# A change to a kernel

A Trainium2 kernel in Tile. Each change is traced through the code before it is run; then its result is given, and at the end why.

## The inputs

From the reference program:

~~~python
D_MODEL = 2048
BATCH = 1
SEQ = 256
DEPTH = 1
NSA_HEADS = 8
NSA_GROUPS = 2
NSA_HPG = NSA_HEADS // NSA_GROUPS
NSA_HD = 128
CMP_LEN = 32
CMP_STRIDE = 16
CMP_HID = 256
SLC_LEN = 64
SLC_TOPK = 16
WINDOW = 512
Q_BLOCK = 128
ML_HEADS = 4
ML_DQK = 128
ML_DV = 256
ML_CHUNK = 64
ML_CONV = 4
D_FF = 5632
FFN_CONV = 3
ALPHA = (2 * DEPTH) ** 0.25
BETA = (8 * DEPTH) ** -0.25
LN_EPS = 1e-5
NEG_INF = -1e30
IN_SIZES = (NSA_HEADS * NSA_HD, 3 * 2 * NSA_GROUPS * NSA_HD, 3 * NSA_HEADS,
            2 * ML_HEADS * ML_DQK, ML_HEADS * ML_DV, 2 * ML_HEADS, ML_HEADS * ML_DV, 2 * D_MODEL)
IN_COLS = (NSA_HEADS * NSA_HD + 3 * 2 * NSA_GROUPS * NSA_HD + 3 * NSA_HEADS
           + 2 * ML_HEADS * ML_DQK + ML_HEADS * ML_DV + 2 * ML_HEADS + ML_HEADS * ML_DV + 2 * D_MODEL)
kernel_name = "nsa_mlstm_convffn_hybrid"
_drawn_inputs = setup_inputs
def setup_inputs(seed: int = 0) -> dict:
    key = jax.random.key(seed)
    ks = jax.random.split(key, 24)
    def nrm(k, shape, scale):
        return jax.random.normal(k, shape, jnp.float32) * scale
    d = D_MODEL
    ml_qk_w = 2 * ML_HEADS * ML_DQK
    f_bias = jnp.linspace(3.0, 6.0, ML_HEADS)[None, :] + nrm(ks[9], (DEPTH, ML_HEADS), 0.1)
    i_bias = nrm(ks[10], (DEPTH, ML_HEADS), 0.1)
    return {
        "x": nrm(ks[0], (BATCH, SEQ, d), 1.0),
        "c": nrm(ks[1], (BATCH, d), 1.0),
        "w_ada": nrm(ks[2], (DEPTH, d, 6 * d), d ** -0.5),
        "b_ada": nrm(ks[3], (DEPTH, 6 * d), 0.01),
        "w_in": nrm(ks[4], (DEPTH, d, IN_COLS), d ** -0.5),
        "cmp_pe": nrm(ks[5], (DEPTH, 2, CMP_LEN, NSA_HD), 0.02),
        "cmp_w1": nrm(ks[6], (DEPTH, 2, CMP_LEN * NSA_HD, CMP_HID), (CMP_LEN * NSA_HD) ** -0.5),
        "cmp_w2": nrm(ks[7], (DEPTH, 2, CMP_HID, NSA_HD), CMP_HID ** -0.5),
        "ml_conv_w": nrm(ks[8], (DEPTH, ML_CONV, ml_qk_w), ML_CONV ** -0.5),
        "ml_conv_b": nrm(ks[11], (DEPTH, ml_qk_w), 0.01),
        "ml_gate_b": jnp.concatenate([i_bias, f_bias], axis=-1),
        "ml_norm_g": 1.0 + nrm(ks[12], (DEPTH, ML_HEADS * ML_DV), 0.02),
        "w_br_nsa": nrm(ks[13], (DEPTH, NSA_HEADS * NSA_HD, d), (NSA_HEADS * NSA_HD) ** -0.5),
        "w_br_ml": nrm(ks[14], (DEPTH, ML_HEADS * ML_DV, d), (ML_HEADS * ML_DV) ** -0.5),
        "w_o": nrm(ks[15], (DEPTH, d, d), BETA * d ** -0.5),
        "w_up": nrm(ks[16], (DEPTH, d, 2 * D_FF), d ** -0.5),
        "ffn_conv_w": nrm(ks[17], (DEPTH, FFN_CONV, D_FF), FFN_CONV ** -0.5),
        "ffn_conv_b": nrm(ks[18], (DEPTH, D_FF), 0.01),
        "w_down": nrm(ks[19], (DEPTH, D_FF, d), BETA * D_FF ** -0.5),
        "ln_g": 1.0 + nrm(ks[20], (DEPTH, 2, d), 0.02),
        "ln_b": nrm(ks[21], (DEPTH, 2, d), 0.01),
    }
def setup_inputs(seed=0):
    import zlib
    import numpy as np
    out = dict(_drawn_inputs(seed))
    spreads = {}
    factors = {'b_ada': 6.782,
     'cmp_pe': 198.59,
     'ml_conv_b': 23.334,
     'ml_norm_g': 92.963,
     'ffn_conv_b': 22.893,
     'ln_b': 3.865}
    for name, (base, spread) in spreads.items():
        noise = np.random.default_rng([zlib.crc32(name.encode()), seed]).standard_normal(out[name].shape)
        drawn = base * np.exp(spread * noise) if base else spread * noise
        out[name] = __import__('jax').numpy.asarray(drawn.astype(out[name].dtype))
    for name, factor in factors.items():
        out[name] = (out[name] * factor).astype(out[name].dtype)
    return out
~~~

## The kernel

This version passes the check below. Parts that the changes do not touch are left out, as marked.

~~~python
from contextlib import ExitStack
import concourse.bass as bass
import concourse.tile as tile
from concourse import mybir
from concourse._compat import with_exitstack
F32 = mybir.dt.float32
F32R = mybir.dt.float32r
AF = mybir.ActivationFunctionType
ALU = mybir.AluOpType
AX = mybir.AxisListType
PSUM = bass.MemoryType.PSUM
P = 128
S = 256
D = 2048
KD = D // P
H, G, HPG, HD = 8, 2, 4, 128
NCMP = 15
CMP_LEN, CMP_STRIDE = 32, 16
MH, MDV = 4, 256
DFF = 5632
KF = DFF // P
ALPHA = 2 ** 0.25
EPS = 1e-5
NEG = -1e30
# ... lines 25 to 34 stand in the diff
    nc = tc.nc
    dbg = dbg or {}
    def dump(name, ap):
        if name in dbg:
            nc.sync.dma_start(dbg[name], ap)
    p0 = ctx.enter_context(tc.tile_pool(name="p0", bufs=1))
    wp = ctx.enter_context(tc.tile_pool(name="wp", bufs=1))
    psm = ctx.enter_context(tc.tile_pool(name="psm", bufs=4, space=PSUM))
    psa = ctx.enter_context(tc.tile_pool(name="psa", bufs=4, space=PSUM))
    cst = p0.tile([P, C_N], F32, name="cst")
    prm = p0.tile([P, R_N], F32, name="prm")
    nc.sync.dma_start(prm, d["prm"])
    nc.sync.dma_start(cst, d["cst"])
# ... lines 48 to 53 stand in the diff
    def t2(shape, name, dt=F32):
        return p0.tile(shape, dt, name=name, tag="t2", bufs=7)
    def bank(pool, name, dt=F32):
# ... lines 57 to 73 stand in the diff
        mm(ps, a, xt[:, k, 1, :], False, False)
        mm(ps, b, xt[:, k, 0, :], False, stop)
    def mm_a(ps, xt, k, t, wh, wl, start, stop):
        xh, xl = xt[:, k, 0, t * P:(t + 1) * P], xt[:, k, 1, t * P:(t + 1) * P]
        mm(ps, xh, wh, start, False)
        mm(ps, xh, wl, False, False)
        mm(ps, xl, wh, False, stop)
    def rstd(var, out_ap, n, nm):
# ... lines 82 to 90 left out
    cs = p0.tile([P, KD], F32, name="cs")
    nc.scalar.activation(cs, prm[:, R_C:R_C + KD], AF.Silu)
    modc = p0.tile([P, 6, KD], F32, name="modc")
    def ada_partial(u):
        acc = [p0.tile([P, 512], F32, name="acc%d" % i, tag="acc%d" % i) for i in range(2)]
        for i in range(8):
            t = load(d["w_ada"][u * 8 + i])
            for j in range(2):
                sc = cs[:, 2 * i + j:2 * i + j + 1]
                w = t[:, j * 512:(j + 1) * 512]
                if i == 0:
                    nc.vector.tensor_scalar(acc[j], w, sc, None, op0=ALU.mult)
                else:
                    nc.vector.scalar_tensor_tensor(acc[j], w, sc, acc[j], op0=ALU.mult, op1=ALU.add)
# ... lines 105 to 119 stand in the diff
                                 prm[:, R_BADA + c0:R_BADA + c0 + 2])
        nc.vector.tensor_scalar(modc[:, m_sc, 2 * p:2 * p + 2], modc[:, m_sc, 2 * p:2 * p + 2],
                                1.0, None, op0=ALU.add)
        yield
    def ada_rows(u, dst, col, c):
        for r in ada_partial(u):
            if r is None:
                yield
        acc = r
        bt = t2([P, 512], "badar")
        nc.sync.dma_start(bt, d["b_ada"][0:1, col:col + 512].to_broadcast([P, 512]))
        ps = bank(psa, "ps_adar")
        for j in range(2):
            mm(ps, ones, acc[j], j == 0, j == 1)
        nc.vector.tensor_add(dst[:, c * 512:(c + 1) * 512], ps, bt)
        yield
    def run_all(g):
        for _ in g:
            pass
# ... lines 139 to 146 stand in the diff
                self.credit -= 1
                try:
                    next(self.q[0])
                except StopIteration:
                    self.q.pop(0)
                    self.credit += 1
        def drain(self):
            while self.q:
                run_all(self.q.pop(0))
            self.credit = 0.0
    tk = Ticker()
    gst = ExitStack()
    pg = gst.enter_context(tc.tile_pool(name="pg", bufs=1))
    hT = p0.tile([P, KD, 2, S], F32R, name="hT", tag="hT")
# ... lines 161 to 172 stand in the diff
        rstd(mv[:, 1:2], mv[:, 2:3], 1, nm)
# ... lines 174 to 181 stand in the diff
            for t in range(2):
# ... lines 183 to 197 stand in the diff
    identr = pa.tile([P, P], F32R, name="identr")
    maskr = pa.tile([P, P], F32R, name="maskr")
    nc.vector.tensor_copy(identr, ident)
    nc.vector.tensor_copy(maskr, msk)
# ... lines 202 to 209 stand in the diff
        if i < 4:
            return KT[:, i - 2].rearrange("p t w k -> p w t k"), "kt"
        if i < 8:
# ... lines 213 to 228 stand in the diff
                    ps = bank(psm, "ps_b")
                for k in range(kn):
                    mm_b(ps[:, (b % 2) * S:(b % 2 + 1) * S], wh, wl, bb * kn + k, hT, k0 + k,
                         k == 0, k == kn - 1)
                if b % 2 == 1:
                    dst, kind = dest_b(b // 2)
                    src = (ps.rearrange("p (w t k) -> p w t k", w=2, t=2) if kind
                           else ps.rearrange("p (a b) -> p a b", a=2))
                    if gi == 0:
# ... lines 238 to 248 stand in the diff
                        mm_a(pss[t][:, :AW], hT, k, t, wh[:, i * AW:(i + 1) * AW],
                             wl[:, i * AW:(i + 1) * AW], k == k0, k == k0 + kn - 1)
            for t in range(2):
                dst = projA[:, t, c * AW:(c + 1) * AW]
                if gi == 0:
# ... lines 254 to 338 stand in the diff
    gb = pa.tile([P, 8], F32, name="gb")
    nc.sync.dma_start(gb, d["ml_gate_b"][0:1, :].to_broadcast([P, 8]))
    gif = pa.tile([P, 2, 8], F32, name="gif")
    nc.vector.tensor_tensor(gif, projA[:, :, A_IF:A_IF + 8], gb[:, None, :].to_broadcast([P, 2, 8]),
                            op=ALU.add)
    sm = pa.tile([P, 8, 2, 4], F32, name="sm")
    lf, mn, fc, uc, mc, em, den, rr = [sm[:, i] for i in range(8)]
# ... lines 346 to 348 left out
    nc.scalar.activation(lf, lf, AF.Ln, bias=1.0)
    nc.vector.tensor_sub(lf, mn, lf)
    ps = bank(psa, "ps_F")
    mm(ps[:, 0:4], upper, lf[:, 0, :], True, True)
    mm(ps[:, 4:8], ones, lf[:, 0, :], True, False)
    mm(ps[:, 4:8], upper, lf[:, 1, :], False, True)
    nc.vector.tensor_copy(fc, ps[:, :8].rearrange("p (a b) -> p a b", a=2))
    nc.vector.tensor_sub(uc, gif[:, :, 0:4], fc)
    ps = bank(psa, "ps_uT")
    for t in range(2):
# ... lines 359 to 365 stand in the diff
        nc.tensor.transpose(ps[:, t * 4:(t + 1) * 4], mT[:, t * P:(t + 1) * P], ident[:4, :4])
# ... lines 367 to 373 stand in the diff
        for h in range(H):
            mm(ps[:, (t * H + h) * 16:(t * H + h + 1) * 16], accQ[:, h, t * P:(t + 1) * P],
               kcT[:, h // HPG, :], True, True)
    cadd = cst[:, C_CADD:C_CADD + 32].rearrange("p (t n) -> p t n", t=2)
    c01 = cst[:, C_C01:C_C01 + 32].rearrange("p (t n) -> p t n", t=2)
    nc.vector.tensor_tensor(Pc, ps[:, :256].rearrange("p (t h n) -> p t h n", t=2, h=H),
                            cadd[:, :, None, :].to_broadcast([P, 2, H, 16]), op=ALU.add)
    Pf = Pc.rearrange("p t h n -> p (t h) n")
    nc.vector.tensor_reduce(sc8[:, 0, :], Pf, axis=AX.X, op=ALU.max)
    nc.vector.tensor_tensor(Pf, Pf, sc8[:, 0, :, None].to_broadcast([P, 16, 16]), op=ALU.subtract)
    nc.scalar.activation(Pf, Pf, AF.Exp, scale=SCALE)
# ... lines 385 to 395 left out
    def nsa_probs(g, t):
        Pt = []
        l8 = pa.tile([P, 4, 2], F32, name="l8", tag="l8", bufs=2)
        nm = pa.tile([P, 4, 2], F32, name="nm", tag="nm", bufs=2)
        mr = maskr[:, None, :]
        for b in range(2 if t == 0 else 4):
# ... lines 402 to 421 left out
            if t == 0:
                for i in range(2):
                    for w in range(2):
                        nc.scalar.activation(pt[:, i, w, :], src[:, i, w, :], AF.Exp,
                                             bias=nm[:, 2 * b + i, w:w + 1], scale=SCALE,
                                             accum_out=l8[:, 2 * b + i, w:w + 1])
            else:
                for w in range(2):
                    nc.scalar.activation(pt[:, :, w, :], src[:, :, w, :], AF.Exp,
                                         bias=nm[:, b, w:w + 1], scale=SCALE,
# ... lines 432 to 441 left out
    def nsa_out(g, t, Pt):
        psy = bank(psa, "ps_y")
        first = True
        for tt in range(t + 1):
            for w in range(2):
# ... lines 447 to 454 left out
                first = False
        ps = bank(psa, "ps_cT")
        for hh in range(HPG):
            nc.tensor.transpose(ps[:16, hh * P:(hh + 1) * P], Pc[:, t, g * HPG + hh, :], ident)
        pT = t2([P, 512], "pT")
        evac(pT[:16], ps[:16])
        mm(psy, vcm[:, g, :], pT[:16], False, True)
        src = psy.rearrange("p (h k) -> p h k", h=HPG)
# ... lines 463 to 472 stand in the diff
        for c0, cn, t0 in ((0, 256, 0), (256, 128, 128)):
            mm(ps[:, c0:c0 + cn], ident[0:4, h:h + 1].to_broadcast([4, P]), nT4[:, t0:t0 + cn], True, False)
            mm(ps[:, c0:c0 + P], maskr, identr, False, True)
        W = t2([P, 384], "W%d" % h)
# ... lines 477 to 484 stand in the diff
        pn = bank(psa, "ps_n")
        pd = bank(psa, "ps_d")
        v = lambda t: projA[:, t, A_MV + h * MDV:A_MV + (h + 1) * MDV]
        mm(pn[:, 0:256], W[:, 0:P], v(0), True, True)
        mm(pn[:, 256:512], W[:, P:2 * P], v(0), True, False)
        mm(pn[:, 256:512], W[:, 2 * P:3 * P], v(1), False, True)
        mm(pd[:, 0:1], W[:, 0:P], ones[:, 0:1], True, True)
        mm(pd[:, 1:2], W[:, P:2 * P], ones[:, 0:1], True, False)
# ... lines 493 to 514 left out
    def ml_out(h):
        ps = bank(psa, "ps_yT")
        for c in range(2):
            for t in range(2):
                nc.tensor.transpose(ps[:, (2 * c + t) * P:(2 * c + t + 1) * P],
                                    num[:, h, t, c * P:(c + 1) * P], ident)
        src = ps.rearrange("p (c s) -> p c s", c=2)
        hi = y_mlT[:, 2 * h:2 * h + 2, 0, :]
        nc.scalar.copy(hi, src)
        nc.vector.tensor_sub(y_mlT[:, 2 * h:2 * h + 2, 1, :], src, hi)
    Ws = []
    for h in range(MH):
# ... lines 527 to 532 stand in the diff
    ml_norm()
# ... lines 534 to 539 stand in the diff
                for h in range(2 * g, 2 * g + 2):
                    ml_out(h)
    fill(NG0)
    dump("y_nsaT", y_nsaT.bitcast(F32))
    dump("y_mlT", y_mlT.bitcast(F32))
    ast.close()
# ... lines 546 to 553 stand in the diff
        if j < NG0:
# ... lines 555 to 616 stand in the diff
    for c in range(4):
        n2 = pm.tile([P, 2, 512], F32, name="n2", tag="n2", bufs=2)
        for t in range(2):
            nc.scalar.activation(n2[:, t, :], xz[:, t, c * 512:(c + 1) * 512], AF.Identity,
                                 bias=mv2[t][:, 1:2], scale=mv2[t][:, 2:3])
        for pp in range(2):
            ps = bank(psa, "ps_n2")
            for i in range(2):
                for t in range(2):
# ... lines 626 to 673 stand in the diff
    return a.transpose(3, 0, 2, 1, 4)
def _pack_a(w, cw):
    import numpy as np
    K, N = w.shape
    a = w.reshape(K // (2 * P), 2, P, N // cw, cw).transpose(3, 0, 2, 1, 4)
    return np.ascontiguousarray(a).reshape(N // cw * (K // (2 * P)), P, 2 * cw)
def pack(inputs):
# ... lines 681 to 685 left out
    i = np.arange(P)
    c[:, C_ID:C_ID + P] = np.eye(P)
    c[:, C_U:C_U + P] = i[:, None] <= i[None, :]
    c[:, C_ONE:C_ONE + P] = 1.0
    c[:, C_MASK:C_MASK + P] = np.where(i[None, :] > i[:, None], NEG, 0.0)
    n = np.arange(16)
    for t in range(2):
# ... lines 693 to 698 stand in the diff
    q[:, R_BADA:R_BADA + 96] = f["b_ada"][0].reshape(96, P).T
    q[:, R_CW:R_CW + 32] = f["ml_conv_w"][0].reshape(4, 8, P).transpose(2, 1, 0).reshape(P, 32)
    q[:, R_CB:R_CB + 8] = f["ml_conv_b"][0].reshape(8, P).T
    q[:, R_FW:R_FW + 3 * KF] = f["ffn_conv_w"][0].reshape(3, KF, P).transpose(2, 1, 0).reshape(P, 3 * KF)
    q[:, R_FB:R_FB + KF] = f["ffn_conv_b"][0].reshape(KF, P).T
    q[:, R_PE:R_PE + 64] = f["cmp_pe"][0].transpose(2, 0, 1).reshape(P, 64)
    r["prm"] = q
# ... lines 706 to 723 left out
    kv = lambda br, k, g: w[:, 1024 + ((br * 2 + k) * 2 + g) * P:1024 + ((br * 2 + k) * 2 + g + 1) * P]
# ... lines 725 to 730 left out
    for prs in GROUPS:
        rows = slice(prs[0] * 2 * P, (prs[-1] + 1) * 2 * P)
        kn = 2 * len(prs)
        nb = 8 // kn
        a = _pack_b(bc[rows], kn).reshape(NBLK // nb, nb, P, kn * P)
        tb.append(a.transpose(0, 2, 1, 3).reshape(NBLK // nb, P, 1024))
        ta.append(_pack_a(ac[rows], AW))
    r["w_in_b"] = np.concatenate(tb)
    r["w_in_a"] = np.concatenate(ta)
    mg = np.stack([_pack_b(w[:, 5664:7712], 8), _pack_b(w[:, 7712:], 8)], 1)
# ... lines 741 to 752 stand in the diff
    import numpy as _np
    import concourse.bacc as _bacc
    import concourse.tile as _tile
    from concourse import mybir as _mybir
    from concourse.bass_utils import run_bass_kernel_spmd as _run
    nc = _bacc.Bacc("TRN2", target_bir_lowering=False, num_devices=1)
# ... lines 759 to 768 left out
~~~

## The check

Each version is built for the chip and then run in the instruction-level simulator with its race detector on. The run must end, and the outputs must be finite and agree with the reference within bounds. A version can fail by a data race, a semaphore race, a deadlock, NaN or inf, wrong values, a read of memory that it has not written, or a refusal by the build. The simulator fills memory that was never written with NaN and refuses most reads of bytes that still belong to an earlier tile. Tile gives a tile its slot at its first write; tiles of one tag take their slots in the order in which the code first writes them, while other ready work may be reordered; a deadlock over slots is found when the kernel is built.

## Change 1, to the kernel above

~~~diff
--- before.py
+++ after.py
@@ -25,10 +25,14 @@
 SCALE = HD ** -0.5
 GROUPS = [[0], [1], [2, 3], [4, 5], [6, 7]]
 NBLK = 24
+NDOWN = 3 * 11 + 2 * 6
+WB = (5, 4, 4)
+NG0 = 6
+PE_UNITS = (0, 2, 4, 6)
 ACOLS = 2592
 AW = 432
 A_IF, A_V, A_MV, A_MO = 24, 32, 544, 1568
-C_ID, C_U, C_ONE, C_MASK, C_CADD, C_C01, C_N = 0, 128, 256, 384, 512, 544, 576
+C_ID, C_U, C_ONE, C_MASK, C_CADD, C_C01, C_SEL, C_N = 0, 128, 256, 384, 512, 544, 576, 608
 (R_C, R_BADA, R_CW, R_CB, R_FW, R_FB, R_PE, R_N) = (0, 16, 112, 144, 152, 284, 328, 392)
 @with_exitstack
 def build(ctx: ExitStack, tc: tile.TileContext, d, out, dbg=None):
@@ -48,6 +52,8 @@
     ident = cst[:, C_ID:C_ID + P]
     upper = cst[:, C_U:C_U + P]
     ones = cst[:, C_ONE:C_ONE + P]
+    sel4 = cst[:, C_SEL:C_SEL + 32]
+    qsel = cst[:, C_SEL:C_SEL + 1]
     msk = cst[:, C_MASK:C_MASK + P]
     def mm(o, lhsT, rhs, start, stop):
         nc.tensor.matmul(o, lhsT, rhs, start=start, stop=stop)
@@ -57,17 +63,23 @@
         return pool.tile([P, 512], dt, name=name, tag="b")
     def load(src):
         n = src.shape[-1]
-        t = wp.tile([P, 1024], F32, name="w", tag="w", bufs=4)
+        t = wp.tile([P, 1024], F32, name="w", tag="w", bufs=WB[0])
         nc.sync.dma_start(t[:, :n], src)
         return t
     def load_split(src):
         n = src.shape[-1]
         t = load(src)
-        wh = wp.tile([P, 1024], F32R, name="wh", tag="wh", bufs=3)
-        wl = wp.tile([P, 1024], F32R, name="wl", tag="wl", bufs=3)
+        wh = wp.tile([P, 1024], F32R, name="wh", tag="wh", bufs=WB[1])
+        wl = wp.tile([P, 1024], F32R, name="wl", tag="wl", bufs=WB[2])
         nc.scalar.copy(wh[:, :n], t[:, :n])
         nc.vector.tensor_sub(wl[:, :n], t[:, :n], wh[:, :n])
         return wh, wl
+    def split_into(t, hi, lo):
+        nc.scalar.copy(hi, t)
+        nc.vector.tensor_sub(lo, t, hi)
+    def mm_c(ps, wh, wl, i, xt, k, start, stop):
+        mm(ps, wh[:, i * P:(i + 1) * P], xt[:, k].rearrange("p a b -> p (a b)"), start, False)
+        mm(ps[:, 0:S], wl[:, i * P:(i + 1) * P], xt[:, k, 0, :], False, stop)
     def mm_b(ps, wh, wl, i, xt, k, start, stop):
         a, b = wh[:, i * P:(i + 1) * P], wl[:, i * P:(i + 1) * P]
         mm(ps, a, xt[:, k, 0, :], start, False)
@@ -105,15 +117,33 @@
             if i < 7:
                 yield
         yield acc
+    def ada_pe(u):
+        ps = bank(psa, "ps_adp")
+        for i in range(8):
+            t = load(d["w_ada"][u * 8 + i])
+            for j in range(2):
+                k = 2 * i + j
+                q = 32 * (k % 4)
+                mm(ps[q:q + 32, :], cs[:, k:k + 1].to_broadcast([P, 32]), t[:, j * 512:(j + 1) * 512],
+                   k < 4, k >= 12)
+            if i < 7:
+                yield
+        acc = t2([P, 512], "adp")
+        nc.scalar.copy(acc, ps)
+        yield acc
     def ada_cols(u, m_sh, m_sc, p):
-        for r in ada_partial(u):
+        pe = u in PE_UNITS
+        for r in (ada_pe if pe else ada_partial)(u):
             if r is None:
                 yield
         acc = r
         ps = bank(psa, "ps_ada")
         for b in range(4):
-            for j in range(2):
-                mm(ps[:, b:b + 1], acc[j][:, b * P:(b + 1) * P], ones[:, 0:1], j == 0, j == 1)
+            if pe:
+                mm(ps[:, b:b + 1], acc[:, b * P:(b + 1) * P], qsel, True, True)
+            else:
+                for j in range(2):
+                    mm(ps[:, b:b + 1], acc[j][:, b * P:(b + 1) * P], ones[:, 0:1], j == 0, j == 1)
         for i, m in ((0, m_sh), (1, m_sc)):
             c0 = m * KD + 2 * p
             nc.vector.tensor_add(modc[:, m, 2 * p:2 * p + 2], ps[:, 2 * i:2 * i + 2],
@@ -139,8 +169,8 @@
     class Ticker:
         def __init__(self):
             self.q, self.credit = [], 0.0
-        def add(self, g):
-            self.q.append(g)
+        def add(self, g, front=False):
+            self.q.insert(min(1, len(self.q)) if front else len(self.q), g)
         def tick(self, n):
             self.credit += n
             while self.credit >= 1 and self.q:
@@ -161,12 +191,18 @@
     nT = pg.tile([P, KD, S], F32, name="nT", tag="u16")
     xt = p0.tile([P, 2, D], F32, name="xt", tag="t16")
     for t in range(2):
-        nc.sync.dma_start(xt[:, t, :], d["x"][t * P:(t + 1) * P, :])
+        for c in (0, 1024):
+            nc.sync.dma_start(xt[:, t, c:c + 1024], d["x"][t * P:(t + 1) * P, c:c + 1024])
+    first_units = [(p, ada_cols(p, 0, 1, p)) for p in GROUPS[0]]
+    for _, g_ in first_units:
+        run_all(g_)
     def ln_stats(src, nm):
         st = p0.tile([P, 4, 6], F32, name="st_" + nm, tag="st", bufs=2)
         for c in range(4):
             nc.vector.bn_stats(st[:, c, :], src[:, c * 512:(c + 1) * 512])
         return ln_aggr(st, nm)
+    def nmr(mv):
+        nc.vector.tensor_scalar(mv[:, 1:2], mv[:, 0:1], mv[:, 2:3], -1.0, op0=ALU.mult, op1=ALU.mult)
     def ln_aggr(st, nm):
         mv = p0.tile([P, 3], F32, name="mv_" + nm, tag="mv", bufs=4)
         nc.vector.bn_aggr(mv[:, 0:2], st)
@@ -174,8 +210,10 @@
         return mv
     for t in range(2):
         mv = ln_stats(xt[:, t, :], "x%d" % t)
-        nc.vector.tensor_scalar(xt[:, t, :], xt[:, t, :], mv[:, 0:1], mv[:, 2:3],
-                                op0=ALU.subtract, op1=ALU.mult)
+        nmr(mv)
+        for c in range(0, D, 512):
+            nc.scalar.activation(xt[:, t, c:c + 512], xt[:, t, c:c + 512], AF.Identity,
+                                 bias=mv[:, 1:2], scale=mv[:, 2:3])
     for p in range(8):
         ps = bank(psa, "ps_nT")
         for i in range(2):
@@ -183,15 +221,18 @@
                 nc.tensor.transpose(ps[:, (2 * i + t) * P:(2 * i + t + 1) * P],
                                     xt[:, t, (2 * p + i) * P:(2 * p + i + 1) * P], ident)
         nc.scalar.copy(nT[:, 2 * p:2 * p + 2, :], ps.rearrange("p (a b) -> p a b", a=2))
-    def modulate(dst, src_of, m_sh, m_sc, p, nm):
+    def modulate(dst, src_of, m_sh, m_sc, p, act):
         tmp = t2([P, 2, S], "hm")
         for i in range(2):
             k = 2 * p + i
-            nc.vector.tensor_scalar(tmp[:, i, :], src_of(i), modc[:, m_sc, k:k + 1],
-                                    modc[:, m_sh, k:k + 1], op0=ALU.mult, op1=ALU.add)
+            if i == 0 and not act:
+                nc.vector.tensor_scalar(tmp[:, i, :], src_of(i), modc[:, m_sc, k:k + 1],
+                                        modc[:, m_sh, k:k + 1], op0=ALU.mult, op1=ALU.add)
+            else:
+                nc.scalar.activation(tmp[:, i, :], src_of(i), AF.Identity, bias=modc[:, m_sh, k:k + 1],
+                                     scale=modc[:, m_sc, k:k + 1])
         nc.scalar.copy(dst[:, 2 * p:2 * p + 2, 0, :], tmp)
         nc.vector.tensor_sub(dst[:, 2 * p:2 * p + 2, 1, :], tmp, dst[:, 2 * p:2 * p + 2, 0, :])
-    NG0 = 8
     gates0 = pg.tile([P, NG0, 512], F32, name="gates0")
     ast = ExitStack()
     pa = ast.enter_context(tc.tile_pool(name="pa", bufs=1))
@@ -202,8 +243,61 @@
     accC = pa.tile([P, 4, S], F32, name="accC", tag="c4")
     KT = pa.tile([P, G, 2, 2, P], F32, name="KT")
     accQ = pa.tile([P, H, S], F32, name="accQ")
-    accM = pa.tile([P, 8, S], F32, name="accM", tag="m8", bufs=2)
+    accM = pa.tile([P, 8, S], F32, name="accM", tag="m8")
     projA = pa.tile([P, 2, ACOLS], F32, name="projA")
+    def conv():
+        for b in range(8):
+            cw = lambda j: prm[:, R_CW + 4 * b + j:R_CW + 4 * b + j + 1]
+            y = t2([P, S], "cvt")
+            nc.scalar.activation(y, accM[:, b, :], AF.Identity, bias=prm[:, R_CB + b:R_CB + b + 1],
+                                 scale=cw(3))
+            for j in (2, 1, 0):
+                sh = 3 - j
+                nc.vector.scalar_tensor_tensor(y[:, sh:], accM[:, b, :S - sh], cw(j), y[:, sh:],
+                                               op0=ALU.mult, op1=ALU.add)
+            nc.scalar.activation(accM[:, b, :], y, AF.Silu)
+    kcT = pa.tile([P, 2, 16], F32, name="kcT")
+    vcm = pa.tile([16, 2, P], F32, name="vcm")
+    def compress():
+        gTs = []
+        w2t = pa.tile([P, 2, 2, P], F32, name="w2t")
+        nc.sync.dma_start(w2t, d["cmp_w2"].rearrange("p (a b c) -> p a b c", a=2, b=2))
+        for kv in range(2):
+            xe = pa.tile([P, 32, 2, 16], F32, name="xe", tag="xe")
+            nc.vector.memset(xe, 0.0)
+            ch = accC[:, 2 * kv:2 * kv + 2, :].rearrange("p g (n q) -> p q g n", q=16)
+            for a in range(2):
+                pe = prm[:, R_PE + 32 * kv + 16 * a:R_PE + 32 * kv + 16 * a + 16]
+                for g in range(2):
+                    nc.vector.tensor_tensor(xe[:, 16 * a:16 * a + 16, g, 0:NCMP],
+                                            ch[:, :, g, a:a + NCMP],
+                                            pe[:, :, None].to_broadcast([P, 16, NCMP]), op=ALU.add)
+            ps = bank(psa, "ps_hid")
+            for i in range(8):
+                t = load(d["cmp_w1"][kv * 8 + i])
+                for l in range(4):
+                    mm(ps[32 * l:32 * l + 32, :256],
+                       xe[:, 4 * i + l, :, :].rearrange("p g n -> p (g n)"),
+                       t[:, l * 256:(l + 1) * 256], i == 0, i == 7)
+                yield
+            hp = t2([P, 256], "hp")
+            nc.vector.tensor_copy(hp, ps[:, :256])
+            ps = bank(psa, "ps_hs")
+            for ho in range(2):
+                mm(ps[:, ho * 32:(ho + 1) * 32], hp[:, ho * P:(ho + 1) * P], sel4, True, True)
+            gt = pa.tile([P, 2, 32], F32, name="gT%d" % kv)
+            nc.scalar.activation(gt, ps[:, :64].rearrange("p (a b) -> p a b", a=2), AF.Gelu_apprx_tanh)
+            gTs.append(gt)
+        ps = bank(psa, "ps_kc")
+        for ho in range(2):
+            mm(ps[:, :32], w2t[:, 0, ho, :], gTs[0][:, ho, :], ho == 0, ho == 1)
+        nc.vector.tensor_copy(kcT, ps[:, :32].rearrange("p (a b) -> p a b", a=2))
+        ps = bank(psa, "ps_vc")
+        for g in range(2):
+            for ho in range(2):
+                mm(ps[:16, g * P:(g + 1) * P], gTs[1][:, ho, g * 16:(g + 1) * 16], w2t[:, 1, ho, :],
+                   ho == 0, ho == 1)
+        nc.vector.tensor_copy(vcm, ps[:16, :2 * P].rearrange("p (a b) -> p a b", a=2))
     def dest_b(i):
         if i < 2:
             return accC[:, 2 * i:2 * i + 2, :], None
@@ -213,16 +307,26 @@
             return accQ[:, 2 * i - 8:2 * i - 6, :], None
         return accM[:, 2 * i - 16:2 * i - 14, :], None
     tb = ta = 0
+    def ada_mod(p):
+        if p not in GROUPS[0]:
+            yield from ada_cols(p, 0, 1, p)
+        modulate(hT, lambda i: nT[:, 2 * p + i, :], 0, 1, p, True)
+        yield
+    for p in GROUPS[0]:
+        run_all(ada_mod(p))
     for gi, prs in enumerate(GROUPS):
-        for p in prs:
-            run_all(ada_cols(p, 0, 1, p))
-            modulate(hT, lambda i: nT[:, 2 * p + i, :], 0, 1, p, "h%d" % p)
+        nxt = GROUPS[gi + 1] if gi + 1 < len(GROUPS) else []
+        if nxt:
+            for p in nxt:
+                tk.add(ada_mod(p))
+        rate = 8.8 * len(nxt) / (12 * len(prs)) if nxt else 0.9
         kn = 2 * len(prs)
         k0 = 2 * prs[0]
         nb = 8 // kn
         for b0 in range(0, NBLK, nb):
             wh, wl = load_split(d["w_in_b"][tb])
             tb += 1
+            tk.tick(rate)
             for bb in range(nb):
                 b = b0 + bb
                 if b % 2 == 0:
@@ -238,11 +342,18 @@
                         nc.scalar.copy(dst, src)
                     else:
                         nc.vector.tensor_add(dst, src, dst)
+                    if not nxt and b == 3:
+                        tk.add(compress())
+                        for p in range(8):
+                            tk.add(ada_cols(12 + p, 3, 4, p))
+                    if not nxt and b == NBLK - 1:
+                        conv()
         for c in range(6):
             pss = [bank(psm, "ps_a%d" % t) for t in range(2)]
             for pi in range(len(prs)):
                 wh, wl = load_split(d["w_in_a"][ta])
                 ta += 1
+                tk.tick(rate)
                 for i in range(2):
                     k = k0 + 2 * pi + i
                     for t in range(2):
@@ -254,85 +365,45 @@
                     nc.scalar.copy(dst, pss[t][:, :AW])
                 else:
                     nc.vector.tensor_add(dst, pss[t][:, :AW], dst)
+        if nxt:
+            tk.drain()
     dump("hT", hT.bitcast(F32))
     dump("accC", accC)
     dump("accQ", accQ)
     dump("projA", projA)
-    for p in range(8):
-        tk.add(ada_cols(12 + p, 3, 4, p))
+    def wide(w, i0, kt, xt, rate, nm):
+        r = []
+        for b in range(2):
+            ps = bank(psm, "ps_" + nm)
+            for hf in range(kt):
+                wh, wl = load_split(w[i0 + b * kt + hf])
+                for k in range(8):
+                    mm_c(ps, wh, wl, k, xt[b], hf * 8 + k, hf == 0 and k == 0,
+                         hf == kt - 1 and k == 7)
+                tk.tick(rate)
+            r.append(ps)
+        return r
+    def narrow(dst, pss):
+        for b, ps in enumerate(pss):
+            nc.scalar.copy(dst[:, b * S:(b + 1) * S], ps[:, S:])
+            nc.vector.tensor_add(dst[:, b * S:(b + 1) * S], ps[:, :S], dst[:, b * S:(b + 1) * S])
     def merge_pair(j, dst, rate):
-        ps = bank(psm, "ps_mg")
-        for b in range(2):
-            for hf in range(2):
-                wh, wl = load_split(d["w_mg"][j * 4 + b * 2 + hf])
-                for k in range(8):
-                    mm_b(ps[:, b * S:(b + 1) * S], wh, wl, k, hT, hf * 8 + k,
-                         hf == 0 and k == 0, hf == 1 and k == 7)
-                tk.tick(rate)
-        return ps
+        narrow(dst, wide(d["w_mg"], j * 4, 2, (hT, hT), rate, "mg"))
     fill_state = [0]
     def fill(n):
         for _ in range(n):
             j = fill_state[0]
             if j < NG0:
-                nc.scalar.copy(gates0[:, j, :], merge_pair(j, None, 0.9))
+                merge_pair(j, gates0[:, j, :], 1.1)
                 fill_state[0] += 1
     y_nsaT = pg.tile([P, H, 2, S], F32R, name="y_nsaT", tag="u16")
     y_mlT = p0.tile([P, 8, 2, S], F32R, name="y_mlT", tag="t16")
-    cv = pa.tile([P, 8, S], F32, name="cv", tag="m8", bufs=2)
-    for b in range(8):
-        cw = lambda j: prm[:, R_CW + 4 * b + j:R_CW + 4 * b + j + 1]
-        nc.scalar.activation(cv[:, b, :], accM[:, b, :], AF.Identity,
-                             bias=prm[:, R_CB + b:R_CB + b + 1], scale=cw(3))
-        for j in (2, 1, 0):
-            sh = 3 - j
-            nc.vector.scalar_tensor_tensor(cv[:, b, sh:], accM[:, b, :S - sh], cw(j), cv[:, b, sh:],
-                                           op0=ALU.mult, op1=ALU.add)
-    gTs = []
-    w2t = t2([P, 2, 2, P], "w2t")
-    nc.sync.dma_start(w2t, d["cmp_w2"].rearrange("p (a b c) -> p a b c", a=2, b=2))
-    for kv in range(2):
-        xe = pa.tile([P, 32, 2, 16], F32, name="xe", tag="xe")
-        nc.vector.memset(xe, 0.0)
-        ch = accC[:, 2 * kv:2 * kv + 2, :].rearrange("p g (n q) -> p q g n", q=16)
-        for a in range(2):
-            pe = prm[:, R_PE + 32 * kv + 16 * a:R_PE + 32 * kv + 16 * a + 16]
-            for g in range(2):
-                nc.vector.tensor_tensor(xe[:, 16 * a:16 * a + 16, g, 0:NCMP], ch[:, :, g, a:a + NCMP],
-                                        pe[:, :, None].to_broadcast([P, 16, NCMP]), op=ALU.add)
-        ps = bank(psa, "ps_hid")
-        for ho in range(2):
-            for i in range(4):
-                t = load(d["cmp_w1"][kv * 8 + ho * 4 + i])
-                for l in range(8):
-                    mm(ps[:, ho * 32:(ho + 1) * 32], t[:, l * P:(l + 1) * P],
-                       xe[:, 8 * i + l, :, :].rearrange("p g n -> p (g n)"),
-                       i == 0 and l == 0, i == 3 and l == 7)
-        gt = pa.tile([P, 2, 32], F32, name="gT%d" % kv)
-        nc.scalar.activation(gt, ps[:, :64].rearrange("p (a b) -> p a b", a=2), AF.Gelu_apprx_tanh)
-        gTs.append(gt)
-        fill(1)
-    nc.scalar.activation(cv, cv, AF.Silu)
-    dump("cv", cv)
-    kcT = pa.tile([P, 2, 16], F32, name="kcT")
-    vcm = pa.tile([16, 2, P], F32, name="vcm")
-    ps = bank(psa, "ps_kc")
-    for ho in range(2):
-        mm(ps[:, :32], w2t[:, 0, ho, :], gTs[0][:, ho, :], ho == 0, ho == 1)
-    nc.vector.tensor_copy(kcT, ps[:, :32].rearrange("p (a b) -> p a b", a=2))
-    ps = bank(psa, "ps_vc")
-    for g in range(2):
-        for ho in range(2):
-            mm(ps[:16, g * P:(g + 1) * P], gTs[1][:, ho, g * 16:(g + 1) * 16], w2t[:, 1, ho, :],
-               ho == 0, ho == 1)
-    nc.vector.tensor_copy(vcm, ps[:16, :2 * P].rearrange("p (a b) -> p a b", a=2))
-    dump("kcT", kcT)
-    dump("vcm", vcm)
+    misc = pa.tile([P, 4, S], F32, name="misc", tag="c4")
     gsig = pa.tile([P, 2, 24], F32, name="gsig")
     nc.scalar.activation(gsig, projA[:, :, 0:24], AF.Sigmoid)
     so = projA[:, :, A_MO:A_MO + 1024]
     nc.scalar.activation(so, so, AF.Sigmoid)
-    ngr = pa.tile([P, 1024], F32, name="ngr", tag="c4")
+    ngr = pa.tile([P, 1024], F32, name="ngr", tag="xe")
     nc.sync.dma_start(ngr, d["ml_norm_g"][0:1, :].to_broadcast([P, 1024]))
     for t in range(2):
         nc.vector.tensor_mul(so[:, t, :], so[:, t, :], ngr)
@@ -359,7 +430,7 @@
         nc.tensor.transpose(ps[:4, t * P:(t + 1) * P], uc[:, t, :], ident)
     uT = t2([4, S], "uT")
     nc.vector.tensor_copy(uT, ps[:4, :S])
-    mT = pa.tile([4, S], F32, name="mT")
+    mT = misc[0:4, 0, :]
     nc.vector.tensor_tensor_scan(mT, uT, uT, 0.0, op0=ALU.max, op1=ALU.max)
     ps = bank(psa, "ps_mc")
     for t in range(2):
@@ -367,7 +438,7 @@
     nc.vector.tensor_add(mc, fc, ps[:, :8].rearrange("p (a b) -> p a b", a=2))
     nc.scalar.activation(em, mc, AF.Exp, scale=-1.0)
     dump("mc", mc)
-    Pc = pa.tile([P, 2, H, 16], F32, name="Pc")
+    Pc = misc[:, 2, :].rearrange("p (t h n) -> p t h n", t=2, h=H)
     sc8 = pa.tile([P, 3, 16], F32, name="sc8")
     ps = bank(psa, "ps_sc")
     for t in range(2):
@@ -463,10 +534,9 @@
         hi = y_nsaT[:, g * HPG:(g + 1) * HPG, 0, t * P:(t + 1) * P]
         nc.scalar.copy(hi, src)
         nc.vector.tensor_sub(y_nsaT[:, g * HPG:(g + 1) * HPG, 1, t * P:(t + 1) * P], src, hi)
-    num = pa.tile([P, MH, 2, MDV], F32, name="num", tag="m8", bufs=2)
     stm = pa.tile([P, MH, 2, 6], F32, name="stm")
     mvm = pa.tile([P, MH, 2, 2], F32, name="mvm")
-    nT4 = pa.tile([4, S], F32, name="nT4")
+    nT4 = misc[0:4, 1, :]
     nc.vector.tensor_scalar(nT4, mT, -1.0, None, op0=ALU.mult)
     def ml_weights(h):
         ps = bank(psa, "ps_w")
@@ -477,8 +547,8 @@
         nc.scalar.activation(W[:, :256], ps[:, :256], AF.Exp, bias=uc[:, 0, h:h + 1])
         nc.scalar.activation(W[:, 256:384], ps[:, 256:384], AF.Exp, bias=uc[:, 1, h:h + 1])
         ps = bank(psa, "ps_S")
-        mm(ps[:, 0:256], cv[:, 4 + h, 0:P], cv[:, h, :], True, True)
-        mm(ps[:, 256:384], cv[:, 4 + h, P:S], cv[:, h, P:S], True, True)
+        mm(ps[:, 0:256], accM[:, 4 + h, 0:P], accM[:, h, :], True, True)
+        mm(ps[:, 256:384], accM[:, 4 + h, P:S], accM[:, h, P:S], True, True)
         nc.vector.scalar_tensor_tensor(W, ps[:, :384], SCALE, W, op0=ALU.mult, op1=ALU.mult)
         return W
     def ml_num(h, W):
@@ -527,6 +597,7 @@
         Ws.append(ml_weights(h))
         if h == 1:
             fill(1)
+    num = pa.tile([P, MH, 2, MDV], F32, name="num", tag="m8")
     for h in range(MH):
         ml_num(h, Ws[h])
     fill(1)
@@ -534,6 +605,7 @@
     for g in range(G):
         for t in range(2):
             Pt = nsa_probs(g, t)
+            tk.tick(1)
             fill(1)
             nsa_out(g, t, Pt)
             if t == 0:
@@ -546,8 +618,8 @@
     mst = ExitStack()
     pm = mst.enter_context(tc.tile_pool(name="pm", bufs=1))
     g1 = pm.tile([P, D], F32, name="g1")
-    for c in range(4):
-        tk.add(ada_rows(8 + c, g1, 2 * D + c * 512, c))
+    for c in (3, 2, 1, 0):
+        tk.add(ada_rows(8 + c, g1, 2 * D + c * 512, c), True)
     mgT = pm.tile([P, KD, 2, S], F32R, name="mgT")
     nc.scalar.activation(gates0, gates0, AF.Sigmoid)
     for j in range(KD):
@@ -555,62 +627,105 @@
             gt = gates0[:, j, :]
         else:
             gt = t2([P, 512], "gt")
-            nc.scalar.activation(gt, merge_pair(j, None, 0.75), AF.Sigmoid)
-        ps = bank(psm, "ps_br")
-        for b, y in ((0, y_nsaT), (1, y_mlT)):
-            wh, wl = load_split(d["w_br"][j * 2 + b])
-            for k in range(8):
-                mm_b(ps[:, b * S:(b + 1) * S], wh, wl, k, y, k, k == 0, k == 7)
-            tk.tick(0.75)
+            merge_pair(j, gt, 0.65)
+            nc.scalar.activation(gt, gt, AF.Sigmoid)
         tmp = t2([P, 512], "mt")
-        nc.vector.tensor_mul(tmp, ps, gt)
+        narrow(tmp, wide(d["w_br"], j * 2, 1, (y_nsaT, y_mlT), 0.65, "br"))
+        nc.vector.tensor_mul(tmp, tmp, gt)
         nc.vector.tensor_add(tmp[:, :S], tmp[:, :S], tmp[:, S:])
         nc.scalar.copy(mgT[:, j, 0, :], tmp[:, :S])
         nc.vector.tensor_sub(mgT[:, j, 1, :], tmp[:, :S], mgT[:, j, 0, :])
     dump("mgT", mgT.bitcast(F32))
     xz = p0.tile([P, 2, D], F32, name="xz", tag="t16")
-    for t in range(2):
-        nc.sync.dma_start(xz[:, t, :], d["x"][t * P:(t + 1) * P, :])
     lnr = pg.tile([P, 2, D], F32, name="lnr", tag="u16")
-    nc.sync.dma_start(lnr[:, 0, :], d["ln_g"][0:1, :].to_broadcast([P, D]))
-    nc.sync.dma_start(lnr[:, 1, :], d["ln_b"][0:1, :].to_broadcast([P, D]))
-    def proj_rows(xT, kn, w, grow, st, rate, nm):
-        for c in range(4):
+    def load_x():
+        for t in range(2):
+            nc.sync.dma_start(xz[:, t, :], d["x"][t * P:(t + 1) * P, :])
+    def load_ln(dst, i):
+        nc.sync.dma_start(dst[:, 0, :], d["ln_g"][i:i + 1, :].to_broadcast([P, D]))
+        nc.sync.dma_start(dst[:, 1, :], d["ln_b"][i:i + 1, :].to_broadcast([P, D]))
+    def residual(ps, t, c0, cn, grow, first, st):
+        tmp = t2([P, 512], "zt")[:, :cn]
+        z = xz[:, t, c0:c0 + cn]
+        nc.vector.tensor_mul(tmp, ps[:, :cn], grow[:, c0:c0 + cn])
+        if first:
+            nc.vector.scalar_tensor_tensor(z, z, ALPHA, tmp, op0=ALU.mult, op1=ALU.add)
+        else:
+            nc.vector.tensor_add(z, z, tmp)
+        if st is not None:
+            for c in range(c0, c0 + cn, 256):
+                nc.vector.bn_stats(st[t][:, c // 256, :], xz[:, t, c:c + 256])
+    def proj_rows(xT, kn, w, base, grow, first, st, hold, rate, nm, hooks=()):
+        n = 0
+        hooks = dict(hooks)
+        for c in range(3):
             pss = [bank(psm, "ps_%s%d" % (nm, t)) for t in range(2)]
             for i in range(kn // 2):
-                wh, wl = load_split(w[c * (kn // 2) + i])
+                wh, wl = load_split(w[base + n])
+                n += 1
                 for j in range(2):
                     k = 2 * i + j
                     for t in range(2):
                         mm_a(pss[t], xT, k, t, wh[:, j * 512:(j + 1) * 512],
                              wl[:, j * 512:(j + 1) * 512], k == 0, k == kn - 1)
                 tk.tick(rate)
-            if c == 3:
-                tk.drain()
+                if n in hooks:
+                    hooks[n]()
             for t in range(2):
-                cs_ = slice(c * 512, (c + 1) * 512)
-                tmp = t2([P, 512], "zt")
-                nc.vector.tensor_mul(tmp, pss[t], grow[:, cs_])
-                nc.vector.scalar_tensor_tensor(xz[:, t, cs_], xz[:, t, cs_], ALPHA, tmp,
-                                               op0=ALU.mult, op1=ALU.add)
-                nc.vector.bn_stats(st[t][:, c, :], xz[:, t, cs_])
+                residual(pss[t], t, c * 512, 512, grow, first, st)
+        for c in range(2):
+            c0 = 1536 + 256 * c
+            pss = [bank(psm, "ps_%s%d" % (nm, t)) for t in range(2)]
+            held = []
+            for k0 in range(0, kn, 4):
+                m = min(4, kn - k0)
+                if hold and c == 1:
+                    t_ = load(w[base + n])
+                    wh, wl = hold(k0, m)
+                    v = t_[:, :m * 256].rearrange("p (k n) -> p k n", k=m)
+                    split_into(v, wh, wl)
+                else:
+                    wh, wl = load_split(w[base + n])
+                    wh, wl = (x[:, :m * 256].rearrange("p (k n) -> p k n", k=m) for x in (wh, wl))
+                n += 1
+                tk.tick(rate)
+                if hold and c == 1:
+                    held.append((k0, m, wh, wl))
+                for j in range(m):
+                    k = k0 + j
+                    for t in range(1 if hold and c == 1 else 2):
+                        mm_a(pss[t][:, :256], xT, k, t, wh[:, j], wl[:, j], k == 0, k == kn - 1)
+            if hold and c == 1:
+                residual(pss[0], 0, c0, 256, grow, first, st)
+                for k0, m, wh, wl in held:
+                    for j in range(m):
+                        k = k0 + j
+                        mm_a(pss[1][:, :256], xT, k, 1, wh[:, j], wl[:, j], k == 0, k == kn - 1)
+                yield
+                residual(pss[1], 1, c0, 256, grow, first, st)
+            else:
+                for t in range(2):
+                    residual(pss[t], t, c0, 256, grow, first, st)
+        yield
     def affine(mv, t, c, lg, lb):
         z = xz[:, t, c * 512:(c + 1) * 512]
         nc.vector.scalar_tensor_tensor(z, z, mv[:, 0:1], lg[:, c * 512:(c + 1) * 512],
                                        op0=ALU.subtract, op1=ALU.mult)
         nc.vector.scalar_tensor_tensor(z, z, mv[:, 2:3], lb[:, c * 512:(c + 1) * 512],
                                        op0=ALU.mult, op1=ALU.add)
-    st = [p0.tile([P, 4, 6], F32, name="st1_%d" % t) for t in range(2)]
-    proj_rows(mgT, KD, d["w_o"], g1, st, 0.75, "o")
+    st = [p0.tile([P, 8, 6], F32, name="st1_%d" % t) for t in range(2)]
+    hold1 = p0.tile([P, KD, 2, 256], F32R, name="hold1", tag="hT")
     mv2 = []
-    for t in range(2):
+    for t, _ in enumerate(proj_rows(
+            mgT, KD, d["w_o"], 0, g1, True, st, lambda k, m: (hold1[:, k:k + m, 0], hold1[:, k:k + m, 1]),
+            0.5, "o", ((4, load_x), (12, lambda: load_ln(lnr, 0)), (22, tk.drain)))):
         mv = ln_aggr(st[t], "z%d" % t)
         st2 = p0.tile([P, 4, 6], F32, name="st2_%d" % t)
         for c in range(4):
             affine(mv, t, c, lnr[:, 0, :], lnr[:, 1, :])
             nc.vector.bn_stats(st2[:, c, :], xz[:, t, c * 512:(c + 1) * 512])
         m = ln_aggr(st2, "n%d" % t)
-        nc.vector.tensor_scalar(m[:, 1:2], m[:, 0:1], m[:, 2:3], -1.0, op0=ALU.mult, op1=ALU.mult)
+        nmr(m)
         mv2.append(m)
     dump("x1", xz)
     h2T = p0.tile([P, KD, 2, S], F32R, name="h2T", tag="hT")
@@ -626,48 +741,62 @@
                     b = 2 * pp + i
                     nc.tensor.transpose(ps[:, (2 * i + t) * P:(2 * i + t + 1) * P],
                                         n2[:, t, b * P:(b + 1) * P], ident)
-            modulate(h2T, lambda i: ps[:, i * S:(i + 1) * S], 3, 4, 2 * c + pp, "g%d%d" % (c, pp))
+            modulate(h2T, lambda i: ps[:, i * S:(i + 1) * S], 3, 4, 2 * c + pp, False)
     dump("h2T", h2T.bitcast(F32))
     mst.close()
     gst.close()
     pf = ctx.enter_context(tc.tile_pool(name="pf", bufs=1))
-    uTt = pf.tile([P, KF, 2, S], F32R, name="uTt")
+    KH = KF // 2
+    uTt = pf.tile([P, KH, 2, S], F32R, name="uTt")
     g2 = pf.tile([P, D], F32, name="g2")
+    lnr2 = pf.tile([P, 2, D], F32, name="lnr2")
+    hold2 = pf.tile([P, KH - KD, 2, 256], F32R, name="hold2")
     for c in range(4):
         tk.add(ada_rows(20 + c, g2, 5 * D + c * 512, c))
-    for j in range(KF):
-        ps = bank(psm, "ps_up")
-        for b in range(2):
-            for hf in range(2):
-                wh, wl = load_split(d["w_up"][j * 4 + b * 2 + hf])
-                for k in range(8):
-                    mm_b(ps[:, b * S:(b + 1) * S], wh, wl, k, h2T, hf * 8 + k,
-                         hf == 0 and k == 0, hf == 1 and k == 7)
-                tk.tick(0.25)
+    def up(j):
+        ag = t2([P, 512], "ag")
+        narrow(ag, wide(d["w_up"], j * 4, 2, (h2T, h2T), 0.4, "up"))
         fw = lambda i: prm[:, R_FW + 3 * j + i:R_FW + 3 * j + i + 1]
         av = t2([P, S], "av")
-        nc.scalar.activation(av, ps[:, :S], AF.Identity, bias=prm[:, R_FB + j:R_FB + j + 1], scale=fw(2))
+        nc.scalar.activation(av, ag[:, :S], AF.Identity, bias=prm[:, R_FB + j:R_FB + j + 1], scale=fw(2))
         for i in (1, 0):
             sh = 2 - i
-            nc.vector.scalar_tensor_tensor(av[:, sh:], ps[:, :S - sh], fw(i), av[:, sh:],
+            nc.vector.scalar_tensor_tensor(av[:, sh:], ag[:, :S - sh], fw(i), av[:, sh:],
                                            op0=ALU.mult, op1=ALU.add)
         nc.scalar.activation(av, av, AF.Silu)
-        nc.vector.tensor_mul(av, av, ps[:, S:])
-        nc.scalar.copy(uTt[:, j, 0, :], av)
-        nc.vector.tensor_sub(uTt[:, j, 1, :], av, uTt[:, j, 0, :])
+        nc.vector.tensor_mul(av, av, ag[:, S:])
+        u = uTt[:, j % KH]
+        nc.scalar.copy(u[:, 0, :], av)
+        nc.vector.tensor_sub(u[:, 1, :], av, u[:, 0, :])
+    for j in range(KH):
+        up(j)
     tk.drain()
-    dump("uTt", uTt.bitcast(F32))
-    lnr2 = p0.tile([P, 2, D], F32, name="lnr2", tag="hT")
-    nc.sync.dma_start(lnr2[:, 0, :], d["ln_g"][1:2, :].to_broadcast([P, D]))
-    nc.sync.dma_start(lnr2[:, 1, :], d["ln_b"][1:2, :].to_broadcast([P, D]))
-    st3 = [p0.tile([P, 4, 6], F32, name="st3_%d" % t) for t in range(2)]
-    proj_rows(uTt, KF, d["w_down"], g2, st3, 0, "d")
-    for t in range(2):
+    load_ln(lnr2, 1)
+    for _ in proj_rows(uTt, KH, d["w_down"], 0, g2, True, None, None, 0, "d"):
+        pass
+    for j in range(KH, KF):
+        up(j)
+    st3 = [p0.tile([P, 8, 6], F32, name="st3_%d" % t) for t in range(2)]
+    hold3 = p0.tile([P, KD, 2, 256], F32R, name="hold3", tag="hT")
+    def hold(k, m):
+        h = hold3[:, k:k + m] if k < KD else hold2[:, k - KD:k - KD + m]
+        return h[:, :, 0], h[:, :, 1]
+    for t, _ in enumerate(proj_rows(uTt, KH, d["w_down"], NDOWN, g2, False, st3, hold, 0, "d")):
         mv = ln_aggr(st3[t], "o%d" % t)
         for c in range(4):
             affine(mv, t, c, lnr2[:, 0, :], lnr2[:, 1, :])
             nc.sync.dma_start(out[t * P:(t + 1) * P, c * 512:(c + 1) * 512],
                               xz[:, t, c * 512:(c + 1) * 512])
+def _pack_rows(w):
+    import numpy as np
+    K = w.shape[0]
+    r = [_pack_a(w[:, :1536], 512)]
+    kp = -(-K // 512) * 512
+    t = np.zeros((kp, 512), w.dtype)
+    t[:K] = w[:, 1536:]
+    t = t.reshape(kp // 512, 4, P, 2, 256).transpose(3, 0, 2, 1, 4)
+    r.append(np.ascontiguousarray(t).reshape(-1, P, 1024))
+    return np.concatenate(r)
 def _pack_b(w, kn):
     K, N = w.shape
     a = w.reshape(K // (P * kn), kn, P, N // P, P)
@@ -693,6 +822,7 @@
         ok = (CMP_STRIDE * n[None, :] + CMP_LEN - 1 <= (t * P + i)[:, None]) & (n[None, :] < NCMP)
         c[:, C_CADD + 16 * t:C_CADD + 16 * t + 16] = np.where(ok, 0.0, NEG)
         c[:, C_C01 + 16 * t:C_C01 + 16 * t + 16] = ok
+    c[:, C_SEL:C_SEL + 32] = (i % 32)[:, None] == np.arange(32)[None, :]
     r["cst"] = c
     q = np.zeros((P, R_N), np.float32)
     q[:, R_C:R_C + KD] = f["c"][0].reshape(KD, P).T
@@ -741,12 +871,13 @@
     r["w_mg"] = mg.reshape(64, P, 1024)
     br = np.stack([_pack_b(f["w_br_nsa"][0], 8)[:, 0], _pack_b(f["w_br_ml"][0], 8)[:, 0]], 1)
     r["w_br"] = br.reshape(32, P, 1024)
-    r["w_o"] = _pack_a(f["w_o"][0], 512)
+    r["w_o"] = _pack_rows(f["w_o"][0])
     up = f["w_up"][0]
     r["w_up"] = np.stack([_pack_b(up[:, :DFF], 8), _pack_b(up[:, DFF:], 8)], 1).reshape(KF * 4, P, 1024)
-    r["w_down"] = _pack_a(f["w_down"][0], 512)
-    w1 = f["cmp_w1"][0].reshape(2, 4, 8, P, 2, P)
-    r["cmp_w1"] = w1.transpose(0, 4, 1, 3, 2, 5).reshape(16, P, 1024)
+    dn = f["w_down"][0]
+    r["w_down"] = np.concatenate([_pack_rows(dn[:DFF // 2]), _pack_rows(dn[DFF // 2:])])
+    w1 = f["cmp_w1"][0].reshape(2, 8, 4, P, 256)
+    r["cmp_w1"] = w1.transpose(0, 1, 3, 2, 4).reshape(16, P, 1024)
     r["cmp_w2"] = f["cmp_w2"][0].reshape(2, 2, P, P).transpose(2, 0, 1, 3).reshape(P, 512)
     return {k: np.ascontiguousarray(v) for k, v in r.items()}
 def kernel(**inputs):
~~~

### Trace

1. Hunks in order.
- Constants: NDOWN, WB, NG0 = 6, PE_UNITS, and `C_SEL` with C_N 608.
- `sel4`/`qsel` views. `wp` bufs go 4/3/3 to 5/4/4. New `split_into` and `mm_c`.
- `ada_pe`: a psa bank written by quadrant; `ada_cols` branches on it.
- Ticker `front`. Chunked x load, early unit 0, `nmr`, LN on ScalarE, `modulate` split over two engines.
- `accM` to one buffer; `conv`, `compress`; kcT/vcm/w2t in pa.
- Group loop: `ada_mod` through the ticker. `wide`/`narrow` replace `merge_pair`'s bank.
- `misc` (tag c4) holds mT, nT4, Pc; `ngr` moves to tag xe; `num` moves later.
- `proj_rows` becomes a generator with hold1/hold3 (tag hT) and hold2.
- FFN in two halves with uTt of 22; packing of w_o, w_down, cmp_w1, sel.

2. SBUF space, tightest phase (pf), in bytes. p0: cst 2432, prm 1568, cs 64, modc 384, acc 4096, hT 32768, t16 16384, t2 14336, statistics about 1280, giving 73312. wp: 13 × 4096 = 53248. pf: uTt 45056, g2 8192, lnr2 16384, hold2 6·2·256·4 = 12288, giving 81920. The sum is 208480. The version before had about 72800 + 40960 + 98304 = 212064 by the same count and fitted, so this phase shrank by about 3.5 KB. Unprinted small tiles are the same in both.

3. The pa phase, by difference. Growth: wp 12288, w2t 2048, cst 128, statistics 384. Savings: gates0 4096, the second m8 buffer 8192, mT/nT4/Pc 3072. Net is 512 bytes less. The pm phase grows by about 8.5 KB, but its tiles (8 + 32 + 8 KB) stay below pa's: 46 KB from accC, KT, accQ, accM, projA and the two small matrices, plus about 8.5 KB of xe, w2t, vcm and others. It fits.

4. `ada_pe`: do four interleaved groups in one bank destroy each other? k = 0..3 start on partitions 0, 32, 64, 96; k = 4..15 accumulate with `k < 4` false. The Trainium skill's PSUM page says a starting matmul clears bits only over the bank × the quadrants it writes, and that groups in different quadrants are independent. The outputs are exactly one quadrant each, and 0/32/64/96 are listed column positions. The stationary operand `to_broadcast([P, 32])` is a step-0 free read. Every partition of ps is written before `nc.scalar.copy(acc, ps)`.

5. The value: quadrant q holds the sum over k ≡ q (mod 4), replicated on 32 rows. `qsel` is column 0 of `(i % 32) == n`, so it has ones at 0, 32, 64, 96, and `acc.T @ qsel` adds each quadrant once. `C_SEL` is filled in `pack`, columns 576..607.

6. `compress`: for i, l the row is 4i + l, and the packing `reshape(2, 8, 4, P, 256).transpose(0, 1, 3, 2, 4)` puts position 4i + l at columns l·256. xe index 16a + q matches it. ps has four quadrants of 32 (g,n) rows; `hp.T @ sel4` sums them into [hid, 32] for each ho. Gelu follows the sum. Correct.

7. Does `compress` end before kcT, `misc` or `ngr` need it? It yields 16 times and takes 17 calls, the last refunded. In group 4, kn = 4, nb = 2: 12 loads of b and 12 of a make 24 ticks of 0.9, 21.6 credits; the first two build up credit on an empty queue. It is added at b == 3, after accC's last write (i = 1), and 22 ticks remain. It ends within the group. Thus accC is fully read before `misc` first takes slot c4, and xe's last reader is emitted before `ngr`'s DMA. Its held psa bank is alone there.

8. Can a held bank starve psa later? Only q[0] runs, and units 12..23 are not in PE_UNITS, so they hold acc0/acc1 rather than a bank during the attention code. `front` inserts at index 1, never before a half-run head, so acc tiles do not interleave.

9. `conv`: called at b == 23 after i = 11 wrote accM[:, 6:8]. y is complete before `activation(accM[:, b, :], y, Silu)`, whose write follows the three shifted reads by tile dependency. `num` takes m8 in `ml_num`, after the four `ml_weights` read accM. The left-out lines of `ml_num` cannot be checked for other names.

10. `mm_c`: the first matmul starts all 512 columns; `wl` adds onto 0:256, whose bits are then set. `narrow` gives ps[:,256:] + ps[:,:256] = hi·hi + hi·lo + lo·hi. `stop` comes only on the left half, but the PSUM page says last_mm has no effect on hardware. Two psm banks per `wide` out of four.

11. gates0: six fills occur (h == 1, after `ml_num`, four in the g/t loop) and `fill(NG0)` guards it, so `gates0[:, 0..5]` is all written before the Sigmoid.

12. g1: is it written before `residual` at n == 8, now that the drain stands at n == 22? The queue had 64 calls for units 12..19. About 4 are spent in group 4, 26.4 in fills and 4 in `tk.tick(1)`, so a head remains. Inserting 3, 2, 1, 0 at index 1 leaves head, 0, 1, 2, 3. The j loop gives 10·4·0.65 + 32·0.65 = 46.8 credits; the head takes at most 8 and the four rows 32, so 40 calls. All of g1 is written before `proj_rows` starts. The drain then finishes modc 3 and 4 before `modulate`.

13. `proj_rows` "o": 24 + 8 = 32 loads; `_pack_rows` gives 3·8 + 2·4 = 32. `load_x` at n == 4 precedes the first residual; y_mlT, the earlier t16 tile, has no later reader. hold1 takes hT's slot after the last merge. At the first yield st[0] has indices 0..5, 6, 7; pss[1]'s matmuls are already emitted, and its residual follows the resume. `affine` touches xz[:, 0] only.

14. w_down: kn = 22 gives 33 + 2·6 = 45 = NDOWN. The tail has m = 4,4,4,4,4,2; `kp` = 3072 pads with zeros, so whole-tile splits read defined bytes. hold: k0 = 16 maps to hold2[0:4], 20 to [4:6]. k0 = 12 ends at hold3[16].

15. uTt reuse: `up(22..43)` overwrites j % 22 after the first `proj_rows` is emitted, a same-tile write-after-read that Tile tracks. h2T's last read is `up(43)`, before hold3 takes tag hT. g2 is drained before the first residual. ALPHA is applied once (first=True, then False).

16. t2 (7 slots): two Ws or four Pt are held while ticks run DVE units without t2, and `narrow` writes gates0 directly. No slot cycle appears. `Pc` as `misc[:, 2, :]` covers 256 elements; mT and nT4 use rows 0 and 1, partitions 0..3.

17. Engines: `nmr` takes pointer and immediate scalars; `activation` with [P,1] bias and scale from SBUF is legal. In `modulate`, VectorE and ScalarE read one PSUM bank, which Tile serializes.

18. Weighing: no step ended in a fault. The riskiest new access is the four-quadrant accumulation in one bank, closed by `mm(ps[q:q + 32, :], ..., k < 4, k >= 12)` with per-quadrant clearing. Next is g1's timing, closed by the credit count of step 12. The forecast is a pass, with residual doubt over left-out lines and builder rules for column tiles.

Verdict before the run: it passes the check (chance of passing: 80 in 100).

### Result

The version passed the check.

## Why change 1 passed

A near version deadlocked:

~~~text
DeadlockException: Deadlock detected!
Tile xz_6680 (needed by I-6767, InstDMACopy from kernel.py::643) is waiting for a slot of tag 't16' of pool 'p0' (bufs=1); all of that tag's slots are held by y_mlT_3334.
Tile lnr_6681 (needed by I-6953, InstDMACopy from kernel.py::645) is waiting for a slot of tag 'u16' of pool 'pg' (bufs=1); all of that tag's slots are held by y_nsaT_3333.
Tile acc0_4643 (needed by I-4647, InstTensorScalarPtr from kernel.py::114) is waiting for a slot of tag 'acc0' (without tag= or offset=, a tile's tag is its name) of pool 'p0' (bufs=1); all of that tag's slots are held by acc0_4479.
[cut]
~~~

From that version to this one:

~~~diff
--- before.py
+++ after.py
@@ -171,5 +171,5 @@
             self.q, self.credit = [], 0.0
         def add(self, g, front=False):
-            self.q.insert(0 if front else len(self.q), g)
+            self.q.insert(min(1, len(self.q)) if front else len(self.q), g)
         def tick(self, n):
             self.credit += n
~~~

The version holds because the ticker never starts a second `ada_partial` while another is half-run. `acc0` and `acc1` are one-slot tags, and a unit keeps them across seven yields. The easiest break is `tk.add(ada_rows(8 + c, g1, ...), True)`. By the printed ticks, about 36 calls have then been spent on units 12..19, at 8 per unit, so the fifth unit stands half-run at the head of the queue.

`self.q.insert(min(1, len(self.q)) if front else len(self.q), g)` puts the rows behind that head, which finishes and frees its pair first.

The near version had `0 if front`. A row unit ran first, and its `i == 0` `tensor_scalar` asked for a new `acc0`: acc0_4643 waits while acc0_4479 holds the only slot. acc0_4479 is likely the half-run unit's tile. Its remaining accesses are emitted after the row units', and their loads likely queue behind the rows' loads in tag `w`, so the slot is never freed. The waits of xz_6680 and lnr_6681 on y_mlT_3334 and y_nsaT_3333 are likely downstream.

The deciding rule, that tiles of one tag are first written in code order, comes from the stated check; the message gives the tag's one slot (bufs=1) and names the tile that holds it. The near version was never built into a program, so nothing reached a chip.

The trace in hindsight. Step 8 decided it: "`front` inserts at index 1, never before a half-run head, so acc tiles do not interleave". The near version's deadlock confirms that this was the real risk, though step 18 ranked the quadrant accumulation and the g1 timing first.

Step 12 is false in "About 4 are spent in group 4": 24 ticks of 0.9 give 21 whole calls, `compress` costs 16 net, so 5 go to unit 12. Its conclusion stands, since 46.8 credits still exceed 40.

Step 2 is false in calling pf the tightest phase. By the trace's own counts the pa phase holds 73312 + 53248 + 28672 for pg + about 55000 for pa, about 210000 bytes, against 208480. That it fits stands, since step 3 finds it 512 bytes smaller than before.

Steps 9 and 16 rest partly on left-out lines (`ml_num`, the tag of the `Pt` tiles). The pass settles, in the simulator, the doubts over column tiles and left-out lines; the chip is not run.

To carry over. When resumable generators share a one-slot tag and a change lets new work jump the queue, count how far the head generator has run at the insertion and check that nothing can start before it finishes.
